# Rebalancing the hi/lo weight splits between engines at kernel start and at the entry to the main expert loop

A Trainium2 kernel in raw Bass, reviewed for correctness before it was run.

## The reference

~~~python
import math
import jax, jax.numpy as jnp
from jax import lax
import numpy as np
D_MODEL = 2048
BATCH = 1
SEQ = 512
DEPTH = 1
CHUNK = 64
Q_BLOCK = 128
HEAD_DIM = 128
N_FOX_HEADS = 8
N_SB_HEADS = 8
D_FOX = N_FOX_HEADS * HEAD_DIM
D_SB = N_SB_HEADS * HEAD_DIM
D_MIX = D_FOX + D_SB
D_IN = 4 * D_FOX + 3 * D_SB + N_FOX_HEADS
N_KEYS = 128
N_EXPERTS = N_KEYS * N_KEYS
PEER_HEADS = 8
PEER_TOPK = 16
PEER_DKEY = 256
PEER_HALF = PEER_DKEY // 2
PEER_TOK_BLOCK = 128
EPS = 1e-6
kernel_name = "fox_stickbreak_peer_hybrid_block"
def rmsnorm(x, g):
    xf = x.astype(jnp.float32)
    r = lax.rsqrt(jnp.mean(xf * xf, axis=-1, keepdims=True) + EPS)
    return (xf * r).astype(x.dtype) * g
def fox_block(q_blk, k_ctx, v_ctx, c_q, c_k, t0):
    logits = jnp.einsum('bhqd,bhkd->bhqk', q_blk, k_ctx,
                        preferred_element_type=jnp.float32) * (HEAD_DIM ** -0.5)
    logits = logits + c_q[..., :, None] - c_k[..., None, :]
    tq = t0 + jnp.arange(q_blk.shape[2])
    tk = jnp.arange(k_ctx.shape[2])
    mask = tk[None, :] <= tq[:, None]
    logits = jnp.where(mask, logits, -jnp.inf)
    p = jax.nn.softmax(logits, axis=-1)
    return jnp.einsum('bhqk,bhkd->bhqd', p.astype(v_ctx.dtype), v_ctx)
def stick_breaking_block(q_blk, k_ctx, v_ctx, t0):
    z = jnp.einsum('bhqd,bhkd->bhqk', q_blk, k_ctx,
                   preferred_element_type=jnp.float32) * (HEAD_DIM ** -0.5)
    tq = t0 + jnp.arange(q_blk.shape[2])
    tk = jnp.arange(k_ctx.shape[2])
    mask = tk[None, :] < tq[:, None]
    log_beta = jax.nn.log_sigmoid(z)
    log_1mb = jnp.where(mask, jax.nn.log_sigmoid(-z), 0.0)
    suffix = lax.cumsum(log_1mb, axis=3, reverse=True) - log_1mb
    a = jnp.where(mask, jnp.exp(log_beta + suffix), 0.0)
    return jnp.einsum('bhqk,bhkd->bhqd', a.astype(v_ctx.dtype), v_ctx)
def hybrid_mixer(xn, w_in, b_forget, q_norm_g, k_norm_g, w_out):
    B, S, _ = xn.shape
    proj = xn @ w_in
    def heads(t, n_heads):
        return t.reshape(B, S, n_heads, HEAD_DIM).transpose(0, 2, 1, 3)
    o = 0
    q_f = rmsnorm(heads(proj[..., o:o + D_FOX], N_FOX_HEADS), q_norm_g); o += D_FOX
    k_f = rmsnorm(heads(proj[..., o:o + D_FOX], N_FOX_HEADS), k_norm_g); o += D_FOX
    v_f = heads(proj[..., o:o + D_FOX], N_FOX_HEADS); o += D_FOX
    gate_f = jax.nn.sigmoid(proj[..., o:o + D_FOX]); o += D_FOX
    q_s = heads(proj[..., o:o + D_SB], N_SB_HEADS); o += D_SB
    k_s = heads(proj[..., o:o + D_SB], N_SB_HEADS); o += D_SB
    v_s = heads(proj[..., o:o + D_SB], N_SB_HEADS); o += D_SB
    f_logit = proj[..., o:o + N_FOX_HEADS].astype(jnp.float32) + b_forget
    log_f = jax.nn.log_sigmoid(f_logit)
    c = jnp.cumsum(log_f, axis=1).transpose(0, 2, 1)
    fox_out, sb_out = [], []
    for i in range(S // Q_BLOCK):
        t0 = i * Q_BLOCK
        end = t0 + Q_BLOCK
        fox_out.append(fox_block(q_f[:, :, t0:end], k_f[:, :, :end], v_f[:, :, :end],
                                 c[:, :, t0:end], c[:, :, :end], t0))
        sb_out.append(stick_breaking_block(q_s[:, :, t0:end], k_s[:, :, :end],
                                           v_s[:, :, :end], t0))
    fox = jnp.concatenate(fox_out, axis=2).transpose(0, 2, 1, 3).reshape(B, S, D_FOX)
    sb = jnp.concatenate(sb_out, axis=2).transpose(0, 2, 1, 3).reshape(B, S, D_SB)
    mixed = jnp.concatenate([fox * gate_f, sb], axis=-1)
    return mixed @ w_out
def peer_ffn(xn, w_pq, sub_keys, u, v):
    B, S, D = xn.shape
    T = B * S
    xt = xn.reshape(T, D)
    q = (xt @ w_pq).reshape(T, PEER_HEADS, 2, PEER_HALF)
    s = jnp.einsum('thcd,hcnd->thcn', q, sub_keys,
                   preferred_element_type=jnp.float32)
    s1, i1 = lax.top_k(s[:, :, 0], PEER_TOPK)
    s2, i2 = lax.top_k(s[:, :, 1], PEER_TOPK)
    cand = (s1[..., :, None] + s2[..., None, :]).reshape(T, PEER_HEADS, PEER_TOPK * PEER_TOPK)
    cidx = (i1[..., :, None] * N_KEYS + i2[..., None, :]).reshape(T, PEER_HEADS, PEER_TOPK * PEER_TOPK)
    top_s, pos = lax.top_k(cand, PEER_TOPK)
    idx = jnp.take_along_axis(cidx, pos, axis=-1)
    g = jax.nn.softmax(top_s, axis=-1).astype(xn.dtype)
    n_blk = T // PEER_TOK_BLOCK
    E = PEER_HEADS * PEER_TOPK
    def block(args):
        xb, ib, gb = args
        ub = u[ib]
        h = jax.nn.gelu(jnp.einsum('ted,td->te', ub, xb), approximate=False)
        vb = v[ib]
        return jnp.einsum('te,ted->td', gb * h, vb)
    out = lax.map(block, (xt.reshape(n_blk, PEER_TOK_BLOCK, D),
                          idx.reshape(n_blk, PEER_TOK_BLOCK, E),
                          g.reshape(n_blk, PEER_TOK_BLOCK, E)))
    return out.reshape(B, S, D)
def setup_inputs(seed: int = 0) -> dict:
    key = jax.random.key(seed)
    ks = jax.random.split(key, 14)
    f32 = jnp.float32
    nrm = lambda k, shape, scale: jax.random.normal(k, shape, f32) * scale
    return {
        "x": jax.random.normal(ks[0], (BATCH, SEQ, D_MODEL), f32),
        "attn_norm_g": 1.0 + nrm(ks[1], (DEPTH, D_MODEL), 0.02),
        "w_in": nrm(ks[2], (DEPTH, D_MODEL, D_IN), D_MODEL ** -0.5),
        "b_forget": 3.0 + nrm(ks[3], (DEPTH, N_FOX_HEADS), 0.5),
        "q_norm_g": 1.0 + nrm(ks[4], (DEPTH, HEAD_DIM), 0.02),
        "k_norm_g": 1.0 + nrm(ks[5], (DEPTH, HEAD_DIM), 0.02),
        "w_out": nrm(ks[6], (DEPTH, D_MIX, D_MODEL), D_MIX ** -0.5),
        "ffn_norm_g": 1.0 + nrm(ks[7], (DEPTH, D_MODEL), 0.02),
        "w_peer_q": nrm(ks[8], (DEPTH, D_MODEL, PEER_HEADS * PEER_DKEY), D_MODEL ** -0.5),
        "peer_sub_keys": nrm(ks[9], (DEPTH, PEER_HEADS, 2, N_KEYS, PEER_HALF), PEER_HALF ** -0.5),
        "peer_u": nrm(ks[10], (DEPTH, N_EXPERTS, D_MODEL), D_MODEL ** -0.5),
        "peer_v": nrm(ks[11], (DEPTH, N_EXPERTS, D_MODEL), PEER_HEADS ** -0.5),
    }
def reference(x, attn_norm_g, w_in, b_forget, q_norm_g, k_norm_g, w_out,
              ffn_norm_g, w_peer_q, peer_sub_keys, peer_u, peer_v):
    h = x
    for l in range(DEPTH):
        xn = rmsnorm(h, attn_norm_g[l])
        h = h + hybrid_mixer(xn, w_in[l], b_forget[l], q_norm_g[l], k_norm_g[l], w_out[l])
        hn = rmsnorm(h, ffn_norm_g[l])
        h = h + peer_ffn(hn, w_peer_q[l], peer_sub_keys[l], peer_u[l], peer_v[l])
    return h
_drawn_inputs = setup_inputs
def setup_inputs(seed=0):
    import zlib
    import numpy as np
    out = dict(_drawn_inputs(seed))
    spreads = {}
    factors = {'q_norm_g': 7.606, 'k_norm_g': 6.608}
    for name, (base, spread) in spreads.items():
        noise = np.random.default_rng([zlib.crc32(name.encode()), seed]).standard_normal(out[name].shape)
        drawn = base * np.exp(spread * noise) if base else spread * noise
        out[name] = __import__('jax').numpy.asarray(drawn.astype(out[name].dtype))
    for name, factor in factors.items():
        out[name] = (out[name] * factor).astype(out[name].dtype)
    return out
~~~

## The kernel before

This version passed the check below.

Parts that the change does not touch are left out, as marked.

~~~python
from contextlib import ExitStack
import concourse.bass as bass
from concourse import mybir
F32 = mybir.dt.float32
F32R = mybir.dt.float32r
BF16 = mybir.dt.bfloat16
U32 = mybir.dt.uint32
ALU = mybir.AluOpType
ACT = mybir.ActivationFunctionType
AX = mybir.AxisListType
P = 128
T = 512
D = 2048
TB = T // P
KC = D // P
HD = 128
NFOX = 8
NSB = 8
HEADS = NFOX + NSB
PH = 8
TOPK = 16
NKEYS = 128
GRP = 4
NGRP = NKEYS // GRP
CH = D // 512
LAG = 17
DB = TB - 1
TD = DB * P
PT = 32
PB = 16
UT = TD - PT - PB
FULL = UT // 32
PQ = P // PT
NMAIN = NGRP - LAG
GT = 32
NGC = TD // GT
GATE_FROM = 16
GATE_STEP = 2
GATE_UNITS = DB * 32 // GATE_STEP
GATE_PARTS = (2, 5)
LOOK_ORDER = (2, 0, 1, 3)
LOOK_AT = {1: GATE_FROM, 3: GATE_FROM + 38}
TURN_AT = (13, GATE_FROM + 12, GATE_FROM + 28)
PAIR_TURN = GATE_FROM + 40
GM = 6
SLOTS = PH * TOPK
PN = SLOTS // PQ
ACT_ROWS = [_b for _b in range(0, (TD - PT - PB) // 4, 2 * GATE_STEP)]
assert GATE_STEP == 2
QB = P // PB
NB = SLOTS // QB
DOT_UNITS = sorted([8, 9, 11, 12, 13, 14, 15] + list(range(20, 39)) + list(range(21, 38, 3)) +
# ... lines 53 to 55 left out
EPS = 1e-6
SQ_ACT = (0, 2, 3)
SCALE = float(HD) ** -0.5
LOWEST = -3.0e38
MASKED = -1.0e30
N_FOX = 1
N_SB = N_FOX + 4 * NFOX
N_OUT = N_SB + 3 * NSB
N_PQ = N_OUT + CH * (HEADS // 4)
N_PRO = N_PQ + 2 * PH
N_MAIN = N_PRO + GRP * LAG
N_TAIL = N_MAIN + 2 * GRP * NMAIN
N_END = N_TAIL + GRP * LAG
N_PROUNITS = GRP * LAG
LO_DVE = N_PRO + 4
assert N_PQ % 2 == 1 and (LO_DVE - N_PQ) % 2 == 0
assert GATE_STEP * GATE_UNITS == DB * 32 and GATE_FROM + GATE_UNITS < N_PROUNITS - 2
M_PQ = N_OUT
M_PRO = M_PQ + 2 * PH
M_MAIN = M_PRO + GRP * LAG
ROW_BUFS = 3
TURN_AHEAD = 3
FC = 40
TAIL_SETS = [(0,)] + [(_r, _r + 1) for _r in range(1, LAG, 2)]
SET_START = [sum(CH * len(_q) for _q in TAIL_SETS[:_n]) for _n in range(len(TAIL_SETS))]
TAIL_UNITS = [(_n, _c, _r) for _n, _q in enumerate(TAIL_SETS) for _c in range(CH) for _r in _q]
assert LAG % 2 == 1 and len(TAIL_UNITS) == GRP * LAG
SLOT_COUNTS = [GM - (_r % 5 == 4) for _r in range(NMAIN)]
# ... lines 84 to 86 left out
GROUP_SLOTS = []
# ... lines 88 to 91 left out
V_ORDER = [0, *range(LAG, NGRP), *range(1, LAG)]
def group_loads(r):
    return r + 1 + 1 + max(0, r - NMAIN)
FOX_OFF = [P * i * (i + 1) // 2 for i in range(TB + 1)]
COL_OFF = [0]
for _j in range(TB):
    COL_OFF.append(COL_OFF[-1] + P * (TB - _j))
TRI = FOX_OFF[TB]
SPLIT_COLS = TB - 1
SP_COLS = COL_OFF[SPLIT_COLS]
def build(nc, x, attn_g, w_f, w_in, b_forget, q_g, k_g, w_out, ffn_g, ffn_row, w_pq, sub_keys, u, v, u_rows,
          v_rows, out):
    ctx = ExitStack()
    with ctx:
        def sb(name, shape, dt=F32):
            return ctx.enter_context(nc.sbuf_tensor(name, shape, dt))
        def sem(name):
            return ctx.enter_context(nc.semaphore(name))
        gate_dram = nc.dram_tensor("gate_scratch", [NGRP, P, NGC, GRP * GT], F32, kind="Internal").ap()
        act_dram = nc.dram_tensor("act_scratch", [NKEYS, P, UT], F32, kind="Internal").ap()
        pair_dram = nc.dram_tensor("pair_scratch", [PB, D], F32, kind="Internal").ap()
        acc_dram = nc.dram_tensor("acc_scratch", [P, DB, D], F32, kind="Internal").ap()
# ... lines 114 to 116 left out
        xl = sb("xl", [P, KC, T], F32R)
        raw = [sb(f"raw{s}", [P, D]) for s in range(2)]
        wh = [sb(f"wh{s}", [P, D], F32R) for s in range(2)]
        wl = [sb(f"wl{s}", [P, D], F32R) for s in range(2)]
        gh = sb("gh", [P, GRP * TD], F32R)
# ... lines 122 to 202 left out
        psum = ctx.enter_context(nc.psum_tensor("bank", [P, 8 * 512], F32))
# ... lines 204 to 206 left out
        TURN_BANKS = [banks[b] for b in (6, 7, 0, 1, 2, 3)]
        CHUNK_BANKS = [[banks[6], banks[7], banks[4], banks[5]], banks[0:4]]
        GATE_BANKS = [banks[6], banks[7], banks[3], banks[1]]
        DENSE_BANKS = [banks[5:8], banks[0:3]]
# ... lines 211 to 221 left out
        decay_ready = sem("decay_ready")
        raw_loaded = [sem(f"raw_loaded{s}") for s in range(2)]
        hi_done = sem("hi_done")
        lo_done = sem("lo_done")
        unit_done = sem("unit_done")
# ... lines 227 to 231 left out
        inv_done = sem("inv_done")
        row_scaled = sem("row_scaled")
        forget_step = sem("forget_step")
        last_scaled = sem("last_scaled")
# ... lines 236 to 319 left out
        block = ctx.enter_context(nc.Block())
        def load(sp, k, src, i=0, stride=0):
            s = k % 2
            if isinstance(i, int) and k + stride * i < 2:
                pass
            else:
                sp.wait_ge(lo_done, k - 1 + stride * i)
            sp.dma_start(raw[s][:], src).then_inc(raw_loaded[s], 16)
        def split_hi(act, k, i=0, stride=0):
            s = k % 2
            act.wait_ge(raw_loaded[s], 16 * (k // 2 + 1) + 8 * stride * i)
            if not (isinstance(i, int) and k + stride * i < 2):
                act.wait_ge(unit_done, k - 1 + stride * i)
            nc.scalar.activation(wh[s][:], raw[s][:], ACT.Copy).then_inc(hi_done, 1)
        def split_lo(pool, k, i=0, stride=0):
            s = k % 2
            pool.wait_ge(hi_done, k + 1 + stride * i)
            nc.gpsimd.tensor_tensor(wl[s][:], raw[s][:], wh[s][:].bitcast(F32),
                                    ALU.subtract).then_inc(lo_done, 1)
        def gemm(pe, k, m, i=0, stride=0, mstride=0, width=T, between=None, pair=gemm_bank):
            s, b = k % 2, m % 2
            w_h = wh[s][:].rearrange("p (c e) -> p c e", e=P)
            w_l = wl[s][:].rearrange("p (c e) -> p c e", e=P)
            pe.wait_ge(lo_done, k + 1 + stride * i)
# ... lines 344 to 355 left out
        def chunk_unit(pe, k, set_, first, final, a_hi, a_lo, prev, i=0, stride=0, each=False, by_block=False):
            s = k % 2
            w_h = wh[s][:].rearrange("p (e n) -> p e n", e=GRP)
            w_l = wl[s][:].rearrange("p (e n) -> p e n", e=GRP)
            pe.wait_ge(lo_done, k + 1 + stride * i)
# ... lines 361 to 399 left out
        def turn_chunk(pe, z, c, blocks=range(TB)):
# ... lines 401 to 403 left out
            for tb in blocks:
                if c == 0:
                    pe.wait_ge(row_scaled, (TB + 1) * z + tb + 1 - (z and tb == DB))
                elif c == KC // 2 and tb == DB:
                    pe.wait_ge(row_scaled, TB + (TB + 1) * z)
                    pe.wait_ge(last_scaled, z + 1)
                mm = nc.tensor.transpose(TURN_BANKS[c % 6][:, tb * P:(tb + 1) * P],
# ... lines 411 to 413 left out
        def norm_gemm(pe, k, m, z):
            s, b = k % 2, m % 2
            if k:
                w_h = wh[s][:].rearrange("p (c e) -> p c e", e=P)
                w_l = wl[s][:].rearrange("p (c e) -> p c e", e=P)
                dst = gemm_bank[b][:]
# ... lines 420 to 437 left out
            last.then_inc(unit_done, 1)
        forget_w = wh[0][:, 0:KC * FC].rearrange("p (c e) -> p c e", e=FC)
        def scale_rows(dve, z, tb, cols=slice(0, D)):
            dve.wait_ge(inv_done, TB * z + tb + 1)
            nc.vector.tensor_scalar(rows[tb][:, cols], acc[:, tb, cols], stat[:, 8 + tb:9 + tb], None,
                                    ALU.mult).then_inc(row_scaled, 1)
        def scale_last(act, z):
            act.wait_ge(inv_done, TB * z + TB)
# ... lines 446 to 471 left out
        def _(sp):
            for tb in range(TB):
                sp.dma_start(acc[:, tb, :], x[tb * P:(tb + 1) * P, :]).then_inc(x_loaded[tb], 16)
            sp.dma_start(raw[0][:, 0:KC * PH], w_f).then_inc(raw_loaded[0], 16)
            sp.dma_start(gains[:, 0, :], attn_g).then_inc(const_loaded, 16)
            sp.dma_start(gains[:, 1, :], ffn_g).then_inc(const_loaded, 16)
# ... lines 478 to 480 left out
            for n in (1, 2):
                load(sp, n, w_in[n - 1])
            with sp.Fori(0, (N_OUT - 3) // 2) as i:
                for k in (3, 4):
                    load(sp, k, w_in[i * 2 + k - 1], i, 2)
            load(sp, N_OUT, w_out[0])
            load(sp, N_OUT + 1, w_out[1])
            load(sp, N_OUT + 2, w_out[2])
            load(sp, N_OUT + 3, w_out[3])
            for tb in range(TB):
                sp.wait_ge(mix_lo, tb + 1)
                sp.dma_start(acc[:, tb, :], x[tb * P:(tb + 1) * P, :]).then_inc(x_loaded[tb], 16)
            sp.dma_start(x_tok, ffn_row.partition_broadcast(P)).then_inc(gain_loaded, 16)
            with sp.Fori(0, 6) as i:
                for k in (4, 5):
                    load(sp, N_OUT + k, w_out[i * 2 + k], i, 2)
            load(sp, N_PQ, w_pq[0])
            load(sp, N_PQ + 1, w_pq[1])
            load(sp, N_PQ + 2, w_pq[2])
            sp.wait_ge(chunk_out, 8 + 16)
            sp.dma_start(acc_dram, acc[:, 0:DB, :]).then_inc(acc_stored, 16)
            sp.wait_ge(xl_done, 32)
            sp.dma_start(keysT, sub_keys).then_inc(keys_loaded, 16)
            load(sp, N_PQ + 3, w_pq[3])
            sp.wait_ge(acc_stored, 16)
            sp.wait_ge(pair_scaled, 1)
# ... lines 507 to 509 left out
            with sp.Fori(1, (2 * PH - 2) // 2) as i:
                for k in (2, 3):
                    load(sp, N_PQ + k, w_pq[i * 2 + k], i, 2)
            load(sp, N_PRO, u[0])
            load(sp, N_PRO + 1, u[1])
            def store_h(et, m, slot, i=0, ms=0):
                evacuated(sp, m, i, ms)
                sp.dma_start(act_dram[et], h_out[slot]).then_inc(h_stored[slot], 16)
            sp.sem_inc(gate_stored, 16)
            for s in range(2):
                sp.sem_inc(h_stored[s], 16)
            for k in range(N_PROUNITS - 1):
                load(sp, N_PRO + k + 2, u[k + 2])
                if k:
                    store_h(k - 1, M_PRO + k - 1, (k - 1) % 2)
                if k == 9:
                    sp.wait_ge(all_chosen, 1)
                    for q in range(QB):
                        sp.dma_start(pb_idx[q * PB:(q + 1) * PB],
                                     p_all[P - PT - PB:P - PT, q * NB:(q + 1) * NB]).then_inc(side_chosen, 16)
                if k == DOT_UNITS[PN - 1] + 1:
                    sp.wait_ge(pair_used, PN)
                    sp.wait_ge(side_stored, 16)
                    for q in range(QB):
                        sp.dma_start(pair_x[q * PB:(q + 1) * PB], pair_dram).then_inc(side_ready, 16)
                if k == DOT_UNITS[-1] + 3:
                    sp.wait_ge(pair_act, 2)
                    sp.wait_ge(side_one, 1)
                    for q in range(QB):
                        sp.dma_start(p_h[P - PT - PB:P - PT, q * NB:(q + 1) * NB],
                                     pb_dots[q * PB:(q + 1) * PB]).then_inc(side_back, 16)
                if k == DOT_UNITS[-1] + 5:
                    sp.wait_ge(pair_used, PN + NB)
                    sp.dma_start(acc[:, 0:DB, :], acc_dram).then_inc(acc_back, 16)
                for q in range(NGC):
                    if k == GATE_FROM + 1 + (8 * q + 7) // GATE_STEP:
                        sp.wait_ge(gate_out, 8 * q + 8 + len(GATE_BANKS))
                        sp.dma_start(gate_chunks[q], gate_piece.rearrange("p (g n) -> p g n", g=NGRP)
                                     ).then_inc(gate_stored, 16)
            def load_acts(r):
                for s in range(2):
                    sp.wait_ge(h_stored[s], V_ORDER[r] * 32 + 48)
                sp.dma_start(h_grp.rearrange("p (e t) -> p e t", e=GRP)[:, :, 0:UT],
                             act_groups[V_ORDER[r]]).then_inc(grp_loaded, 16)
            def load_gates(group):
                sp.dma_start(g_grp, gate_groups[group]).then_inc(grp_loaded, 16)
            sp.wait_ge(gate_stored, 16 * NGC + 16)
            sp.wait_ge(choice_done, 1)
            load_acts(0)
            load_gates(V_ORDER[0])
            load(sp, N_MAIN + 1, u[N_PROUNITS + 1])
            for k in (N_PROUNITS - 2, N_PROUNITS - 1):
                store_h(k, M_PRO + k, k % 2)
            def main_sp(g, v_units, v_next, last):
                for k in range(8):
                    kk = k + 2
                    if kk < 4:
                        src = u[g * 4 + (GRP * LAG + kk)]
                    elif kk < 8:
                        src = v[v_units + (kk - 4)]
                    elif not last:
                        src = u[g * 4 + (GRP * (LAG + 1) + kk - 8)]
                    else:
                        src = v[v_next + (kk - 8)]
                    load(sp, N_MAIN + kk, src, g, 8)
                    if k == 2:
                        sp.wait_ge(w_lo, g + 1)
                        load_gates(g + LAG)
            main_sp(0, CH * V_ORDER[0], None, False)
            with sp.Fori(1, NMAIN - 1) as g:
                main_sp(g, g * 4 + CH * (LAG - 1), None, False)
            main_sp(NMAIN - 1, CH * V_ORDER[NMAIN - 1], CH * V_ORDER[NMAIN], True)
            def load_group(r):
                sp.wait_ge(w_gated, NMAIN + r)
                load_acts(NMAIN + r)
                sp.wait_ge(w_lo, NMAIN + r)
                load_gates(V_ORDER[NMAIN + r])
            def load_tail(n):
                if n < GRP * LAG:
                    _, c, r = TAIL_UNITS[n]
                    load(sp, N_TAIL + n, v[CH * V_ORDER[NMAIN + r] + c])
            for q, members in enumerate(TAIL_SETS):
                for i in range(CH * len(members)):
                    if i == 0 and 2 * q + 1 < LAG:
                        load_group(2 * q + 1)
                    if i == (3 if q == 0 else 4) and 2 * q + 2 < LAG:
# ... lines 596 to 609 left out
            sp.wait_ge(y_stored, 16 * (CH + DB))
        @block.gpsimd
        def _(pool):
            nc.gpsimd.memset(ones[:], 1.0)
            nc.gpsimd.memset(neg_ones, -1.0)
            nc.gpsimd.memset(ident[:], 0.0)
            nc.gpsimd.memset(fox_mask, 0.0)
            nc.gpsimd.memset(eps[:], EPS)
            nc.gpsimd.memset(minus, -1.0)
            nc.gpsimd.memset(zeros, 0.0).then_inc(const_base, 1)
            pool.wait_ge(const_base, 1)
            nc.gpsimd.iota(iota128[:], [[1, P]], base=0, channel_multiplier=0,
                           allow_small_or_imprecise_dtypes=True)
            nc.gpsimd.iota(iota16[:], [[1, TOPK]], base=0, channel_multiplier=0,
                           allow_small_or_imprecise_dtypes=True)
            nc.gpsimd.affine_select(out=neg_tri, in_=neg_ones, compare_op=ALU.is_ge, fill=0.0,
                                    base=0, pattern=[[-1, P]], channel_multiplier=1)
            nc.gpsimd.affine_select(out=strict, in_=ones[:], compare_op=ALU.is_gt, fill=0.0,
                                    base=0, pattern=[[1, P]], channel_multiplier=-1)
            nc.gpsimd.affine_select(out=sb_mask, in_=fox_mask, compare_op=ALU.is_gt, fill=MASKED,
                                    base=0, pattern=[[1, P]], channel_multiplier=-1)
            nc.gpsimd.affine_select(out=ident[:], in_=ident[:], compare_op=ALU.not_equal, fill=1.0,
                                    base=0, pattern=[[-1, P]], channel_multiplier=1).then_inc(const_base, 1)
            pool.wait_ge(const_base, 2)
            nc.gpsimd.affine_select(out=fox_mask, in_=fox_mask, compare_op=ALU.is_ge, fill=MASKED,
                                    base=0, pattern=[[-1, P]], channel_multiplier=1)
            nc.gpsimd.tensor_copy(ident_b, ident[:]).then_inc(const_ready, 1)
            nc.gpsimd.tensor_copy(neg_tri_r, neg_tri).then_inc(decay_ready, 1)
            nc.gpsimd.tensor_copy(neg_ones_r, neg_ones).then_inc(decay_ready, 1)
            nc.gpsimd.tensor_copy(cl, zeros[0:96 + PH])
            nc.gpsimd.tensor_copy(cr, zeros[0:96 + PH]).then_inc(const_base, 1)
            pool.wait_ge(const_base, 3)
            for q in (32, 96):
                nc.gpsimd.tensor_copy(cl[q:q + PH], minus[q:q + PH]).then_inc(decay_ready, 1)
            for q in (0, 64):
                nc.gpsimd.tensor_scalar(cr[q:q + PH], minus[q:q + PH], -1.0, None,
                                        ALU.mult).then_inc(decay_ready, 1)
            pool.wait_ge(decay_ready, 6)
            pool.wait_ge(row_scaled, TB)
            split_lo(pool, 1)
            with pool.Fori(0, (N_PQ - 1) // 2) as i:
                split_lo(pool, 2, i, 2)
                split_lo(pool, 3, i, 2)
            pool.wait_ge(row_scaled, 2 * TB + 1)
            pool.wait_ge(last_scaled, 2)
            split_lo(pool, N_PQ + 1)
            with pool.Fori(0, (LO_DVE - N_PQ - 2) // 2) as i:
                split_lo(pool, N_PQ + 2, i, 2)
                split_lo(pool, N_PQ + 3, i, 2)
            pool.wait_ge(acc_stored, 16)
            pool.wait_ge(pair_chosen, PQ)
            for j in range(PN + NB):
                if j >= 2:
                    pool.wait_ge(pair_used, j - 1)
                if j == PN:
                    pool.wait_ge(side_chosen, 16 * QB)
                mine = p_idx[:, j:j + 1] if j < PN else pb_idx[:, j - PN:j - PN + 1]
                nc.gpsimd.indirect_dma_start(
                    out=pair_rows[j % 2], out_offset=None, in_=u_rows,
                    in_offset=bass.IndirectOffsetOnAxis(ap=mine, axis=0)
                ).then_inc(pair_gathered[j % 2], 16)
            pool.wait_ge(gate_stored, 16 * NGC + 16)
            pool.wait_ge(choice_done, 1)
            nc.gpsimd.memset(h_grp.rearrange("p (e t) -> p e t", e=GRP)[:, :, UT:TD], 1.0).then_inc(ones_set, 1)
            pool.wait_ge(chosen_done, 1)
            def gather(table, slot, n):
                if n >= ROW_BUFS:
                    pool.wait_ge(gather_used, n - ROW_BUFS + 1)
                nc.gpsimd.indirect_dma_start(
                    out=rows_g[n % ROW_BUFS], out_offset=None, in_=table,
                    in_offset=bass.IndirectOffsetOnAxis(ap=g_idx[:, slot:slot + 1], axis=0)
                ).then_inc(gathered[n % ROW_BUFS], 16)
            for r in range(len(GROUP_SLOTS)):
                for j, slot in enumerate(GROUP_SLOTS[r]):
                    gather(u_rows, slot, turn_of(r, j, False))
                for j, slot in enumerate(GROUP_SLOTS[r]):
                    gather(v_rows, slot, turn_of(r, j, True))
        @block.scalar
        def _(act):
            act.wait_ge(const_base, 1)
            nc.scalar.activation(warm[:], eps[:], ACT.Sqrt)
            act.wait_ge(const_ready, 1)
            def root_act(tb):
                nc.scalar.activation(stat[:, 4 + tb:5 + tb], stat[:, tb:tb + 1], ACT.Sqrt,
                                     bias=eps[:, 0:1], scale=1.0 / D).then_inc(root_done, 1)
            for n, tb in enumerate(SQ_ACT):
                act.wait_ge(x_loaded[tb], 16)
                if n:
                    act.wait_ge(sumsq_done, n)
                nc.scalar.activation(squares, acc[:, tb, :], ACT.Square,
                                     accum_out=stat[:, tb:tb + 1]).then_inc(sumsq_done, 1)
                act.wait_ge(sumsq_done, n + 1)
                root_act(tb)
                if tb == 0:
                    act.wait_ge(sumsq_side, 1)
                    root_act(1)
            scale_last(act, 0)
            act.wait_ge(raw_loaded[0], 16)
            act.wait_ge(forget_step, 2)
            nc.scalar.activation(forget_w[:, :, 0:PH], raw[0][:, 0:KC * PH].rearrange("p (c e) -> p c e", e=PH),
                                 ACT.Copy).then_inc(hi_done, 1)
            act.wait_ge(const_loaded, 16 * 5)
            for c in range(KC):
                hi_chunk(act, 0, c)
                if c == 5:
                    split_hi(act, 1)
            def forget_act():
                evacuated(act, 0)
                nc.scalar.activation(ftmp, flog, ACT.Abs).then_inc(act_step, 1)
                act.wait_ge(act_step, 1)
                nc.scalar.activation(ftmp, ftmp, ACT.Exp, scale=-1.0).then_inc(act_step, 1)
                act.wait_ge(act_step, 2)
                nc.scalar.activation(ftmp, ftmp, ACT.Ln, bias=ones[0:PH, 0:1]).then_inc(act_step, 1)
            def gate_act(p):
                act.wait_ge(unit_done, p * 4 + 5)
                wait_from(act, mixed_done, p)
                nc.scalar.activation(gT, gemm_bank[0][:], ACT.Exp, scale=-1.0).then_inc(freed[0], 1)
            def exp_act(p):
                wait_from(act, pt_done, p * 4)
                for i in range(TB):
                    act.wait_ge(nmax_done, p * 4 + i + 1)
                    nc.scalar.activation(fox_at(prob, i), banks[i][:, 0:(i + 1) * P], ACT.Exp,
                                         bias=fox_stat[:, i:i + 1],
                                         accum_out=fox_stat[:, 4 + i:5 + i]).then_inc(exp_done, 1)
            def square_act(h, c):
                act.wait_ge(freed[(1 + c) % 2], h * 2 + (1 + c) // 2 + 1)
                wait_from(act, qk_normed, h * 2)
                nc.scalar.activation([q_sq, k_sq][c], [q_raw, k_raw][c], ACT.Square).then_inc(sq_done, 1)
            def value_act(k, i=0, stride=0):
                act.wait_ge(unit_done, k + 1 + stride * i)
                nc.scalar.activation(vT, gemm_bank[k % 2][:], ACT.Copy).then_inc(freed[k % 2], 1)
            def rms_act(h):
                for c, buf in enumerate((q_sq, k_sq)):
                    act.wait_ge(ss_done, h * 2 + c + 1)
                    nc.scalar.activation(buf, banks[c][:], ACT.Sqrt, bias=eps[:, 0:1],
                                         scale=1.0 / HD).then_inc(rms_done, 1)
            def fox_act(h, p):
                if p is not None:
                    gate_act(p)
                split_hi(act, 2, h, 4)
                if p is not None:
                    exp_act(p)
                else:
                    forget_act()
                split_hi(act, 3, h, 4)
                square_act(h, 0)
                split_hi(act, 4, h, 4)
                square_act(h, 1)
                value_act(3, h, 4)
                split_hi(act, 5, h, 4)
                rms_act(h)
            fox_act(0, None)
# ... lines 762 to 784 left out
            def stick_pair_act(i, peeled):
                for r in range(2):
                    k = N_SB + 3 * r
                    s = i * 2 + r
                    if peeled and r == 0:
                        gate_act(NFOX - 1)
                        split_hi(act, k + 1)
                        exp_act(NFOX - 1)
                        query_act(k)
                        split_hi(act, k + 2)
                        split_hi(act, k + 3)
                    else:
                        value_act(k - 1, i, 6)
                        split_hi(act, k + 1, i, 6)
                        softplus_act(s - 1)
                        query_act(k, i)
                        split_hi(act, k + 2, i, 6)
                        weight_act(s - 1)
                        split_hi(act, k + 3, i, 6)
            stick_pair_act(0, True)
            with act.Fori(1, NSB // 2) as i:
# ... lines 806 to 823 left out
            for n in range(N_PQ - N_OUT):
                split_hi(act, N_OUT + n + 1)
                if n in (5, 9, 13):
                    for tb in range(TB):
# ... lines 828 to 834 left out
            for c in range(KC):
                hi_chunk(act, 1, c)
                if c == 5:
                    split_hi(act, N_PQ + 1)
            def query_out(k, m, i=0):
                act.wait_ge(unit_done, k + 1 + 2 * i)
# ... lines 841 to 846 left out
            query_slot(0, 0, True)
            split_hi(act, N_PQ + 2)
            query_slot(1, 0, True)
            with act.Fori(1, PH) as i:
                for j in (0, 1):
                    split_hi(act, N_PQ + j + 1, i, 2)
                    query_slot(j, i, False)
            def gelu_act(k, m, slot, et, i=0, ks=0, ets=0):
# ... lines 855 to 857 left out
            def rows_act(b):
# ... lines 859 to 870 left out
                last.then_inc(row_done, 1)
            for k in range(N_PROUNITS):
                if k:
                    gelu_act(N_PRO + k - 1, M_PRO + k - 1, (k - 1) % 2, k - 1)
                split_hi(act, N_PRO + k + 1)
                if k == 3:
                    act.wait_ge(diff_done, 1)
# ... lines 878 to 884 left out
                if GATE_FROM < k <= GATE_FROM + GATE_UNITS:
                    for b in range(GATE_STEP * (k - 1 - GATE_FROM), GATE_STEP * (k - GATE_FROM)):
# ... lines 887 to 889 left out
                        nc.scalar.activation(
                            gate_piece.rearrange("p (i t) -> p t i", t=GT)[:, 4 * (b % 8):4 * (b % 8) + 4],
                            GATE_BANKS[b % 4][:].rearrange("p (t i) -> p t i", t=4),
                            ACT.Copy).then_inc(gate_out, 1)
            k = N_PROUNITS - 1
            gelu_act(N_PRO + k, M_PRO + k, k % 2, k)
            def dots_gelu(r):
# ... lines 897 to 905 left out
            def main_act(g, last):
                for k in range(8):
                    if 1 <= k <= 4:
                        j = k - 1
                        act.wait_ge(unit_done, g * 8 + (N_MAIN + k))
                        nc.scalar.activation(h_grp[:, j * TD:j * TD + UT], main_bank[(M_MAIN + j) % 2][:, 0:UT],
                                             ACT.Gelu).then_inc(freed[(M_MAIN + j) % 2], 1)
                    split_hi(act, N_MAIN + k + 1, g, 8)
                    if k == 0:
                        act.wait_ge(w_gated, g + 1)
                        act.wait_ge(unit_done, g * 8 + N_MAIN)
                        nc.scalar.activation(gh[:].rearrange("p (e c t) -> p e c t", e=GRP, t=GT), gated,
                                             ACT.Copy).then_inc(w_hi, 1)
# ... lines 919 to 925 left out
            for q, members in enumerate(TAIL_SETS):
                for i in range(CH * len(members)):
                    n = SET_START[q] + i
                    if n + 1 < GRP * LAG:
                        split_hi(act, N_TAIL + n + 1)
                    if i == (0 if q == 0 else 1) and 2 * q + 1 < LAG:
                        tail_w_act(2 * q + 1)
# ... lines 933 to 937 left out
        def _(dve):
            dve.wait_ge(const_ready, 1)
            def lo(k):
                dve.wait_ge(hi_done, k + 1)
                nc.vector.tensor_tensor(wl[k % 2][:], raw[k % 2][:], wh[k % 2][:].bitcast(F32),
                                        ALU.subtract).then_inc(lo_done, 1)
            nc.vector.tensor_copy(wh[0][:, 0:512], zeros).then_inc(forget_step, 1)
            nc.vector.tensor_copy(wh[0][:, 512:KC * FC], zeros[:, 0:KC * FC - 512]).then_inc(forget_step, 1)
            dve.wait_ge(x_loaded[1], 16)
            nc.vector.tensor_tensor_reduce(out=rows[1], in0=acc[:, 1, :], in1=acc[:, 1, :], scale=1.0,
                                           scalar=0.0, op0=ALU.mult, op1=ALU.add,
                                           accum_out=stat[:, 1:2]).then_inc(sumsq_side, 1)
            for tb in range(TB):
# ... lines 951 to 953 left out
                scale_rows(dve, 0, tb, slice(0, D if tb < DB else D // 2))
            dve.wait_ge(hi_done, 1)
            nc.vector.tensor_tensor(forget_w[:, :, 32:32 + PH],
                                    raw[0][:, 0:KC * PH].rearrange("p (c e) -> p c e", e=PH),
                                    forget_w[:, :, 0:PH].bitcast(F32), ALU.subtract).then_inc(lo_done, 1)
            dve.wait_ge(const_loaded, 16 * 5)
# ... lines 960 to 1124 left out
            dve.wait_ge(gain_loaded, 16)
            dve.wait_ge(row_scaled, 2 * TB + 1)
            dve.wait_ge(last_scaled, 2)
            nc.vector.tensor_tensor(rows[DB - 1][P // 2:P], rows[DB - 1][P // 2:P], x_tok[P // 2:P],
# ... lines 1129 to 1299 left out
            hot(1)
            for k in range(GATE_FROM, N_PROUNITS):
                ahead = GATE_STEP * (k - GATE_FROM) + 2
                lo(N_PRO + k + 1)
# ... lines 1304 to 1338 left out
                nc.vector.tensor_tensor(lo, gated, hi.bitcast(F32), ALU.subtract).then_inc(w_lo, 1)
            def dot(r, j):
                n = turn_of(r, j, False)
                b = n % ROW_BUFS
                dve.wait_ge(gathered[b], 16 * (n // ROW_BUFS + 1))
                nc.vector.tensor_tensor_reduce(out=rows_g[b], in0=rows_g[b], in1=x_tok, scale=1.0,
                                               scalar=0.0, op0=ALU.mult, op1=ALU.add,
                                               accum_out=dots[:, j:j + 1]).then_inc(gather_used, 1)
            def coefs(r):
                slots_r = GROUP_SLOTS[r]
                ns = len(slots_r)
                dve.wait_ge(dots_act, r + 1)
                nc.vector.tensor_tensor(dots[:, GM:GM + ns], dots[:, 0:ns], g_wt[:, slots_r.start:slots_r.stop],
                                        ALU.mult).then_inc(coef_done, 1)
            def add_row(r, j):
                n = turn_of(r, j, True)
                b = n % ROW_BUFS
                dve.wait_ge(gathered[b], 16 * (n // ROW_BUFS + 1))
                if j == 0:
                    dve.wait_ge(coef_done, r + 1)
                if n:
                    dve.wait_ge(gather_used, n)
                nc.vector.scalar_tensor_tensor(out=acc[:, DB, :], in0=rows_g[b],
                                               scalar=dots[:, GM + j:GM + j + 1], in1=acc[:, DB, :],
                                               op0=ALU.mult, op1=ALU.add).then_inc(gather_used, 1)
            dve.wait_ge(chosen_done, 1)
            dve.wait_ge(gwt_done, 1)
            def main_chunk(g, c):
                add_sets(dve, N_MAIN + 8 * g + GRP + c, c)
            def main_lo(g, k):
                lo(N_MAIN + 8 * g + k)
            def main_rest(g):
                gate_rest(g, *(buf[:].rearrange("p (e c t) -> p e c t", e=GRP, t=GT) for buf in (gh, gl)))
            def tail_rest(r):
                gate_rest(NMAIN + r, tail_weights(xh, r), tail_weights(xl, r))
            gate_mult(0)
            dve.wait_ge(acc_back, 16)
            for g in range(NMAIN):
                if g:
                    main_chunk(g - 1, 3)
                main_lo(g, 1)
                main_rest(g)
                if g:
                    add_row(g - 1, 4)
                main_lo(g, 2)
                if g and len(GROUP_SLOTS[g - 1]) > 5:
                    add_row(g - 1, 5)
                dot(g, 0)
                main_lo(g, 3)
                dot(g, 1)
                dot(g, 2)
                main_lo(g, 4)
                dot(g, 3)
                main_lo(g, 5)
                dot(g, 4)
                if len(GROUP_SLOTS[g]) > 5:
                    dot(g, 5)
                main_chunk(g, 0)
                main_lo(g, 6)
                coefs(g)
                gate_mult(g + 1)
                add_row(g, 0)
                main_chunk(g, 1)
                main_lo(g, 7)
                if g == NMAIN - 1:
                    tail_rest(0)
                add_row(g, 1)
                main_chunk(g, 2)
                main_lo(g, 8)
                add_row(g, 2)
                add_row(g, 3)
            def tail_chunk(q, c):
                n = len(TAIL_SETS[q])
                if q < len(TAIL_SETS) - 1 or c < CH - 1:
                    add_sets(dve, N_TAIL + SET_START[q] + n * c + n - 1, c)
                else:
# ... lines 1415 to 1501 left out
        def _(pe):
# ... lines 1503 to 1690 left out
            with pe.Fori((PAIR_TURN - GATE_FROM) // 4, GATE_UNITS // 4) as i:
                gate_units(i)
            for k in range(GATE_FROM + GATE_UNITS, N_PROUNITS):
                gemm(pe, N_PRO + k, M_PRO + k, width=UT)
            pe.wait_ge(gate_out, DB * 32 + len(GATE_BANKS))
# ... lines 1696 to 1698 left out
            with pe.Fori(0, NMAIN) as g:
                for k in range(GRP):
                    gemm(pe, N_MAIN + k, M_MAIN + k, g, 8, 4, UT, pair=main_bank)
                pe.wait_ge(w_lo, g + 1)
                for c in range(CH):
                    v_chunk(N_MAIN + GRP + c, c, c, lambda e: gh[:, e * TD:(e + 1) * TD],
                            lambda e: gl[:, e * TD:(e + 1) * TD], g, 8, 4)
            for n, (q, c, r) in enumerate(TAIL_UNITS):
# ... lines 1707 to 1714 left out
_INS = ["x", "attn_g", "w_f", "w_in", "b_forget", "q_g", "k_g", "w_out", "ffn_g", "ffn_row", "w_pq",
        "sub_keys", "u", "v", "u_rows", "v_rows"]
def kernel(x, attn_norm_g, w_in, b_forget, q_norm_g, k_norm_g, w_out, ffn_norm_g, w_peer_q,
# ... lines 1718 to 1756 left out
    for name in _INS:
        a = np.ascontiguousarray(data[name])
        arrays[f"in_{name}"] = a
        args.append(nc.dram_tensor(f"in_{name}", a.shape, mybir.dt.from_np(a.dtype), kind="ExternalInput").ap())
    args.append(nc.dram_tensor("out_y", (T, D), F32, kind="ExternalOutput").ap())
# ... lines 1762 to 1766 left out
~~~

## The change

The change takes the first full weight split off the scalar engine, which is busy with the transposed activation chunks. GpSimd now rounds weight tile 1 into `wh[1]` and forms its low part as soon as the tile is loaded and the forget weights are split. At the start of the main expert phase, the load of tile `N_MAIN + 1` is issued before the group loads. Its low part is formed before the first gate multiply, so that the tensor engine waits less.

~~~diff
--- before.py
+++ after.py
@@ -554,11 +554,11 @@
             def load_gates(group):
                 sp.dma_start(g_grp, gate_groups[group]).then_inc(grp_loaded, 16)
             sp.wait_ge(gate_stored, 16 * NGC + 16)
             sp.wait_ge(choice_done, 1)
+            load(sp, N_MAIN + 1, u[N_PROUNITS + 1])
             load_acts(0)
             load_gates(V_ORDER[0])
-            load(sp, N_MAIN + 1, u[N_PROUNITS + 1])
             for k in (N_PROUNITS - 2, N_PROUNITS - 1):
                 store_h(k, M_PRO + k, k % 2)
             def main_sp(g, v_units, v_next, last):
                 for k in range(8):
@@ -644,9 +644,11 @@
             for q in (0, 64):
                 nc.gpsimd.tensor_scalar(cr[q:q + PH], minus[q:q + PH], -1.0, None,
                                         ALU.mult).then_inc(decay_ready, 1)
             pool.wait_ge(decay_ready, 6)
-            pool.wait_ge(row_scaled, TB)
+            pool.wait_ge(hi_done, 1)
+            pool.wait_ge(raw_loaded[1], 16)
+            nc.gpsimd.tensor_copy(wh[1][:], raw[1][:]).then_inc(hi_done, 1)
             split_lo(pool, 1)
             with pool.Fori(0, (N_PQ - 1) // 2) as i:
                 split_lo(pool, 2, i, 2)
                 split_lo(pool, 3, i, 2)
@@ -710,10 +712,8 @@
                                  ACT.Copy).then_inc(hi_done, 1)
             act.wait_ge(const_loaded, 16 * 5)
             for c in range(KC):
                 hi_chunk(act, 0, c)
-                if c == 5:
-                    split_hi(act, 1)
             def forget_act():
                 evacuated(act, 0)
                 nc.scalar.activation(ftmp, flog, ACT.Abs).then_inc(act_step, 1)
                 act.wait_ge(act_step, 1)
@@ -1370,14 +1370,15 @@
             def main_rest(g):
                 gate_rest(g, *(buf[:].rearrange("p (e c t) -> p e c t", e=GRP, t=GT) for buf in (gh, gl)))
             def tail_rest(r):
                 gate_rest(NMAIN + r, tail_weights(xh, r), tail_weights(xl, r))
+            main_lo(0, 1)
             gate_mult(0)
             dve.wait_ge(acc_back, 16)
             for g in range(NMAIN):
                 if g:
                     main_chunk(g - 1, 3)
-                main_lo(g, 1)
+                    main_lo(g, 1)
                 main_rest(g)
                 if g:
                     add_row(g - 1, 4)
                 main_lo(g, 2)
~~~

## The check

The check is the build for the chip, then a run in the instruction-level simulator with its race detector on. The run must end, and the outputs must be finite and agree with the reference within bounds. The ways it can end:

A. it passes
B. a data race: two accesses to the same memory (SBUF, PSUM or DRAM) that nothing orders, a PSUM bank conflict among them
C. a semaphore race: a wait that different increments can meet, or an increment or clear that is not ordered with a wait and can change what the wait sees
D. deadlock or hang: instructions wait on each other for ever, whether the build finds the cycle, the simulator stops, or the run times out
E. NaN or inf turns up in an output or on the way
F. wrong values: finite, but they differ from the reference by more than the check allows
G. a read of memory that was never written or still holds another tile's data, or an access out of bounds
H. the build refuses the kernel: no space, an operand or instruction that the hardware rules do not allow, or a check of the builder such as low-precision accumulation
I. the chip stops the program with an error

## The review, before the run

**Main-phase entry**

The constants give N_OUT = 57, N_PQ = 73, N_PRO = 89 and N_MAIN = 157. Tile `N_MAIN + 1` is 158, in slot 0.

- The moved load waits for `lo_done >= 157`. The vector loop up to `lo(N_PRO + k + 1)` supplies that without needing any group load.
- `raw_loaded[0]` must reach 16·80. Even tiles 0 to 158 make 80 loads, so the count holds.
- `main_lo(0, 1)` now precedes `gate_mult(0)` and needs `hi_done >= 159`. In `main_act(0)`, `split_hi(act, N_MAIN + k + 1, g, 8)` comes before `act.wait_ge(w_gated, g + 1)`, so there is no cycle.
- `wl[0]` was last read by unit 156. The hi split waits for `unit_done >= 157`, so reuse is safe.
- `load_acts(0)` needs only 48 on each `h_stored`, reached early. `grp_loaded` still needs both loads for group 0.
- The loop runs `main_lo(g, 1)` only for `g > 0`, so each lo is made once.

**Start: data and numerics**

- The pool copy writes fp32 into an F32R tile, as `neg_tri_r` already does. The low part is computed from whatever high part was stored, so the rounding engine does not matter.
- `hi_done` and `lo_done` keep their totals.
- `split_hi(act, 3)` rewrites `wh[1]` only after `unit_done >= 2`.
- The copy and the subtract cover the same partitions. The Trainium skill's "GPSIMD Engine Reference" places the stale-read hazard between different cores, so the same-core pair is not the main worry.

**Start: `hi_done`**

All increments visible before the change came from the scalar engine in program order. Now increment 1 is scalar (forget weights), one is GpSimd (tile 1) and one is scalar (tile 2).

`pool.wait_ge(hi_done, 1)` orders the first against GpSimd's. Nothing visible orders GpSimd's against scalar's tile 2. `split_hi(act, 2, h, 4)` waits for `raw_loaded[0] >= 32` and `unit_done >= 1`. Unit 0 is the forget GEMM, which needs `lo_done >= 1` and the x chunks but nothing of tile 1.

So `pool.wait_ge(hi_done, k + 1 + stride * i)` with k = 1 asks for 2. Either forget + tile 1 or forget + tile 2 can meet it. In the second case the copy's completion is not what the wait proves.

**Start: `lo_done` (least trusted)**

Vector makes increment 1 after `dve.wait_ge(hi_done, 1)`, reading `raw[0]` and writing the low columns of `forget_w`. GpSimd makes tile 1's increment after the same `hi_done >= 1`, `raw_loaded[1]` and its own copy. These two chains have no edge between them.

Two waits ask for 1: SP's `sp.wait_ge(lo_done, k - 1 + stride * i)` for tile 2, and the forget GEMM's wait on its low weights. GpSimd's increment alone could satisfy both. SP could then overwrite `raw[0]` while vector still reads it.

Before the change, tile 1's high part came after `hi_chunk(act, 0, 5)`. With `TURN_AHEAD = 3`, transpose 5 presumably follows forget matmuls that had already waited for `lo_done >= 1`. Tile 1's low part was therefore ordered behind vector's increment. Removing `if c == 5: split_hi(act, 1)` and `pool.wait_ge(row_scaled, TB)` removes that chain.

**Likely timing**

Vector's op has 128 elements per partition. GpSimd must do a 2048-element copy and a 2048-element two-input subtract; the skill's GPSIMD page measures about 4.5 µs for a two-input op of that size. The simulated order is probably the intended one and the values come out right. A detector that asks whether another increment could have met the wait would still object.

**Remaining doubt**

The body of `norm_gemm` and the aliasing of `rows` are hidden. An edge from GpSimd's copy to unit 0 would close the `hi_done` doubt, but the `lo_done` one would remain.

Chances: A 0.14, B 0.09, C 0.70, D 0.02, E 0.01, F 0.01, G 0.01, H 0.01, I 0.01.

Forecast: C

## The result

The version failed with a semaphore race.

~~~text
SemaphoreRace: Pool (I-943) increments semaphore 112:lo_done from 1 to 2 and is not ordered after SP (I-64)'s wait for it >= 1, which can be met by DVE (I-4599) (incremented it to 1) and also by this update: on hardware the wait may pass after either.
~~~

## The repair

A later version passed the same check. Against the failing version:

~~~diff
--- before.py
+++ after.py
@@ -642,18 +642,19 @@
             for q in (32, 96):
                 nc.gpsimd.tensor_copy(cl[q:q + PH], minus[q:q + PH]).then_inc(decay_ready, 1)
             for q in (0, 64):
                 nc.gpsimd.tensor_scalar(cr[q:q + PH], minus[q:q + PH], -1.0, None,
                                         ALU.mult).then_inc(decay_ready, 1)
             pool.wait_ge(decay_ready, 6)
             pool.wait_ge(hi_done, 1)
             pool.wait_ge(raw_loaded[1], 16)
             nc.gpsimd.tensor_copy(wh[1][:], raw[1][:]).then_inc(hi_done, 1)
+            pool.wait_ge(lo_done, 1)
             split_lo(pool, 1)
             with pool.Fori(0, (N_PQ - 1) // 2) as i:
                 split_lo(pool, 2, i, 2)
                 split_lo(pool, 3, i, 2)
             pool.wait_ge(row_scaled, 2 * TB + 1)
             pool.wait_ge(last_scaled, 2)
             split_lo(pool, N_PQ + 1)
             with pool.Fori(0, (LO_DVE - N_PQ - 2) // 2) as i:
                 split_lo(pool, N_PQ + 2, i, 2)
@@ -707,18 +708,19 @@
                     root_act(1)
             scale_last(act, 0)
             act.wait_ge(raw_loaded[0], 16)
             act.wait_ge(forget_step, 2)
             nc.scalar.activation(forget_w[:, :, 0:PH], raw[0][:, 0:KC * PH].rearrange("p (c e) -> p c e", e=PH),
                                  ACT.Copy).then_inc(hi_done, 1)
             act.wait_ge(const_loaded, 16 * 5)
             for c in range(KC):
                 hi_chunk(act, 0, c)
+            act.wait_ge(lo_done, 2)
             def forget_act():
                 evacuated(act, 0)
                 nc.scalar.activation(ftmp, flog, ACT.Abs).then_inc(act_step, 1)
                 act.wait_ge(act_step, 1)
                 nc.scalar.activation(ftmp, ftmp, ACT.Exp, scale=-1.0).then_inc(act_step, 1)
                 act.wait_ge(act_step, 2)
                 nc.scalar.activation(ftmp, ftmp, ACT.Ln, bias=ones[0:PH, 0:1]).then_inc(act_step, 1)
             def gate_act(p):
                 act.wait_ge(unit_done, p * 4 + 5)
~~~

## Which parts matter

Each of these was run through the same check:

- only the part of the repair at lines 651 to 651 (from `split_lo(pool, 1)`) of the failing version: failed with a semaphore race ("SemaphoreRace: Activation (I-2262) increments semaphore 111:hi_done from 2 to 3 and is not ordered after Pool (I-944)'s wait for it >= 2, which can be met by Pool (I-941) (incremented it to 2) and also by this update: on hardware the wait may pass after either.")
- only the part of the repair at lines 716 to 716 (from `def forget_act():`) of the failing version: failed with a semaphore race, as before

## Why

**The fault**

`lo_done` is a counter with two independent producers at kernel start. DVE makes one increment when it forms the low part of the forget weights: `forget_w[:, :, 0:PH].bitcast(F32), ALU.subtract).then_inc(lo_done, 1)`, after `dve.wait_ge(hi_done, 1)`. Pool makes another in `split_lo(pool, 1)`.

In the failing version Pool reaches that call after `pool.wait_ge(hi_done, 1)`, `pool.wait_ge(raw_loaded[1], 16)` and its own copy into `wh[1]`. None of these depends on DVE's subtract. Both chains start from the scalar engine's first `hi_done` increment and then run side by side.

SP's `load(sp, 2, ...)` executes `sp.wait_ge(lo_done, k - 1 + stride * i)` with k = 2, a wait for 1. It is meant to prove that DVE has finished reading `raw[0]`, which the load overwrites. Either increment can satisfy it.

In the simulated run DVE came first and Pool took the counter from 1 to 2. The message says just that, and adds that Pool's update could also have met the wait.

**The second fault behind it**

`split_lo(pool, 1)` waits for `hi_done` at k + 1 = 2. The count of 2 should come from Pool's copy, the only `hi_done` increment in the printed Pool code. The scalar engine's `split_hi(act, 2, h, 4)` also increments `hi_done`, and no printed line orders it after Pool's wait. The run with only the Pool line reports this: Activation increments from 2 to 3, not ordered after Pool's wait for 2.

**Why the earlier version passed**

There `split_hi(act, 1)` was issued by the scalar engine after `hi_chunk(act, 0, 5)`. The visible early `hi_done` increments were therefore in one program order, and Pool's low part followed that split.

How `hi_chunk` was ordered behind DVE's increment lies in bodies left out. The deleted `pool.wait_ge(row_scaled, TB)` cannot have been that edge. The printed DVE code calls `scale_rows` for all four blocks before it makes its `lo_done` increment.

**The repair**

- `pool.wait_ge(lo_done, 1)` stands before Pool's first `lo_done` increment, so only DVE can meet it. Pool's update is then always the second. SP's wait for 1 again means that DVE is done. With this line alone, the reported race moved to `hi_done`.
- `act.wait_ge(lo_done, 2)` stands before `fox_act(0, None)`, hence before `split_hi(act, 2, h, 4)`. A count of 2 needs both DVE's increment and Pool's subtract, and that subtract comes after Pool's wait for `hi_done >= 2`. The scalar engine's increment of `hi_done` from 2 to 3 is thus ordered after that wait. With this line alone the check failed as before, because it does not order Pool against DVE.

Both lines are needed. They add real ordering edges, so they cure the races and do not merely silence the check. The copy into `wh[1]` stays early on Pool; the wait on `lo_done` there holds the subtract, not the copy.

No cycle arises. DVE's increment needs only the scalar engine's first split and earlier work. Pool's increment needs that and the load of tile 1.

**What has nothing to do with it**

The main-phase edits are unchanged in the repaired version, which passed: the earlier load of `N_MAIN + 1` and the hoisted `main_lo(0, 1)`. Having Pool write the high part is also kept: that move is what took away the old order, but with the two waits it passes.

**Not settled**

The runs do not show whether PE's first unit had the same ambiguity in its `lo_done` wait, since most of the body of `norm_gemm` is left out. The full text of the run with only the scalar line is not printed either.

## On a chip

It could do harm: if Pool's increment landed first, SP could refill `raw[0]` while DVE still reads it, and the forget weights' low part could be wrong. By the code this needs Pool's two 2048-element operations to beat DVE's 128-element one and any earlier work DVE still has to finish; the Trainium skill's "SBUF — State Buffer" says a two-input DVE operation can be fully blocked by a GpSimd one that reads SBUF, so the margin can be smaller than the sizes suggest. No chip run is shown, and the simulated order was the intended one.

## The review in hindsight

The forecast was right. The deciding step was listing the producers of `lo_done` and finding that "These two chains have no edge between them", then naming SP's wait for tile 2 as one that either increment can meet. That is the tool's message. The `hi_done` doubt was also real, as the run with only the Pool line shows.

One step is imprecise: removing the split alone was enough to remove the chain. The review says that removing the split and "`pool.wait_ge(row_scaled, TB)` removes that chain". The `row_scaled` wait never carried that order: DVE's printed `scale_rows` calls come before its `lo_done` increment, so reaching TB says nothing about the subtract.

The timing paragraph compared sizes and one measured GpSimd time and left out the SBUF port that DVE and GpSimd share.

## What to carry to other kernels

When a step of a counted semaphore moves to another engine, list every producer of the early counts and ask whether each wait can be met by any other increment. Two producers released by the same event are unordered, unless some other edge joins them, even if one is much shorter. Order the later producer behind the earlier one, as the wait on `lo_done` does here, or hold the next producer until the waiter has passed, as the scalar engine's wait does. Each message printed here names one race, and a second one stood behind the first, so check the partner semaphore of a handshake as well.
